# A change to a kernel

A Trainium2 kernel in Tile. Each change is traced through the code before it is run; then its result is given, and at the end why.

## The inputs

From the reference program:

~~~python
D_MODEL = 1024
BATCH = 1
SEQ = 512
DEPTH = 1
N_MIXERS = 4
CHUNK = 64
CONV_K = 5
PLE_DIM = 256
GDN_QK_HEADS = 8
GDN_V_HEADS = 16
GDN_HEAD_DIM = 128
GDN_KEY_WIDTH = GDN_QK_HEADS * GDN_HEAD_DIM
GDN_VAL_WIDTH = GDN_V_HEADS * GDN_HEAD_DIM
GDN_CONV_CH = 2 * GDN_KEY_WIDTH + GDN_VAL_WIDTH
GDN_IN = GDN_CONV_CH + GDN_VAL_WIDTH + 4 * GDN_V_HEADS
M2_D_INNER = 2 * D_MODEL
M2_HEAD_DIM = 64
M2_HEADS = M2_D_INNER // M2_HEAD_DIM
M2_GROUPS = 4
M2_HEADS_PER_GROUP = M2_HEADS // M2_GROUPS
M2_STATE = 128
M2_CONV_CH = M2_D_INNER + 2 * M2_GROUPS * M2_STATE
M2_IN = M2_D_INNER + M2_CONV_CH + 2 * M2_HEADS
HG_EXPAND = 128
HG_HEADS = D_MODEL // HG_EXPAND
HG_WIDTH = HG_HEADS * HG_EXPAND
HG_IN = 5 * HG_WIDTH
GLA_HEADS = 4
GLA_KEY_WIDTH = D_MODEL // 2
GLA_VAL_WIDTH = D_MODEL
GLA_K = GLA_KEY_WIDTH // GLA_HEADS
GLA_V = GLA_VAL_WIDTH // GLA_HEADS
GLA_GATE_RANK = 16
GLA_GATE_TEMP = 16.0
GLA_IN = 2 * GLA_KEY_WIDTH + 2 * GLA_VAL_WIDTH + 2 * GLA_GATE_RANK
~~~

The reference program's inputs, by name, type and shape:

~~~text
x: float32 [1, 512, 1024]
p: float32 [1, 1, 512, 256]
gdn_w_in: float32 [1, 1024, 6208]
gdn_conv_w: float32 [1, 5, 4096]
gdn_a_log: float32 [1, 2, 16]
gdn_dt_bias: float32 [1, 2, 16]
gdn_norm_w: float32 [1, 128]
gdn_w_out: float32 [1, 2048, 1024]
m2_w_in: float32 [0, 1024, 5184]
m2_conv_w: float32 [0, 5, 3072]
m2_conv_b: float32 [0, 3072]
m2_a_log: float32 [0, 2, 32]
m2_dt_bias: float32 [0, 2, 32]
m2_d: float32 [0, 32]
m2_norm_w: float32 [0, 2048]
m2_w_out: float32 [0, 2048, 1024]
hg_w_in: float32 [0, 1024, 5120]
hg_lb_logits: float32 [1, 1024]
hg_norm_w: float32 [0, 128]
hg_w_out: float32 [0, 1024, 1024]
gla_w_in: float32 [0, 1024, 3104]
gla_w_gk: float32 [0, 2, 16, 512]
gla_b_gk: float32 [0, 2, 512]
gla_norm_w: float32 [0, 256]
gla_w_out: float32 [0, 1024, 1024]
ln_g: float32 [1, 2, 1024]
ln_b: float32 [1, 2, 1024]
moe_w_group: float32 [1, 1024, 4]
moe_b_group: float32 [1, 4]
moe_w_router: float32 [1, 1024, 32]
moe_b_router: float32 [1, 32]
moe_w_gate: float32 [1, 4, 8, 1024, 256]
moe_w_up: float32 [1, 4, 8, 1024, 256]
moe_w_down: float32 [1, 4, 8, 256, 1024]
pe_w_gate: float32 [1, 1024, 1024]
pe_w_proj: float32 [1, 256, 1024]
~~~

## The kernel

This version passes the check below. Parts that the changes do not touch are left out, as marked.

~~~python
from contextlib import ExitStack
import concourse.bass as bass
import concourse.tile as tile
from concourse import mybir
from concourse._compat import with_exitstack
F32 = mybir.dt.float32
F32R = mybir.dt.float32r
BF16 = mybir.dt.bfloat16
I32 = mybir.dt.int32
AF = mybir.ActivationFunctionType
OP = mybir.AluOpType
AX = mybir.AxisListType
PSUM = bass.MemoryType.PSUM
P = 128
S = 512
D = 1024
KT = 8
NC_ = 4
NH = 16
NP = 8
ALPHA = 2.0 ** 0.25
EPS = 1e-6
LN_EPS = 1e-5
NEG = -1.0e30
VS = 2
RA = 8
RB = 4
WS = 3
@with_exitstack
def program(ctx: ExitStack, tc: tile.TileContext, a: dict, out: bass.AP, dbg=None):
    nc = tc.nc
    V, A, G, T = nc.vector, nc.scalar, nc.gpsimd, nc.tensor
    consts = ctx.enter_context(tc.tile_pool(name="consts", bufs=1, side="left"))
    psum = ctx.enter_context(tc.tile_pool(name="psum", bufs=2, space=PSUM))
    cst = consts.tile([P, 6, P], F32, name="cst")
    nc.sync.dma_start(cst, a["cst"])
    ident, UI, US, LI, LS, ones = (cst[:, i, :] for i in range(6))
    cvw = consts.tile([P, 32, 5], F32, name="cvw")
    nc.sync.dma_start(cvw, a["conv_w"])
    gdnv = consts.tile([P, 2, 32], F32, name="gdnv")
    nc.sync.dma_start(gdnv[:, 0], a["a_log"].to_broadcast([P, 32]))
    nc.sync.dma_start(gdnv[:, 1], a["dt_bias"].to_broadcast([P, 32]))
    nw = consts.tile([P, 1], F32, name="nw")
    nc.sync.dma_start(nw, a["norm_w"])
    negm = consts.tile([P, 2, P], F32, name="negm")
# ... lines 46 to 48 left out
    big = tl.enter_context(tc.tile_pool(name="big", bufs=1, side="left"))
    wp = tl.enter_context(tc.tile_pool(name="wp", bufs=4, side="left"))
    hd = tr.enter_context(tc.tile_pool(name="hd", bufs=4, side="right"))
    wk = tr.enter_context(tc.tile_pool(name="wk", bufs=2, side="right"))
    dramp = ctx.enter_context(tc.tile_pool(name="dramp", bufs=1, space=bass.MemoryType.DRAM))
    xh = big.tile([P, KT, S], F32R, name="xh")
    xl = big.tile([P, KT, S], F32R, name="xl")
    wab = big.tile([P, KT, 64], F32, name="wab")
    nc.sync.dma_start(wab, a["w_ab"])
    pab = psum.tile([P, NC_, 64], F32, name="pmisc")
    for kt in range(KT):
        xr = wk.tile([P, S], F32, name="cv", bufs=2)
# ... lines 61 to 66 left out
    sm = tr.enter_context(tc.tile_pool(name="sm", bufs=1, side="right"))
    def sq(n, shape=(P, NC_, 32)):
        return sm.tile(list(shape), F32, name=n)
# ... lines 70 to 73 left out
    V.tensor_scalar(beta, beta, 1.0, None, op0=OP.add)
    V.reciprocal(beta, beta)
    tmp4 = wk.tile([P, 4, NC_, 32], F32, name="cv")
    e1, u1, d1, m1 = (tmp4[:, i] for i in range(4))
    A.activation(e1, ax, AF.Abs)
    A.activation(e1, e1, AF.Exp, scale=-1.0)
    V.tensor_scalar(u1, e1, 1.0, None, op0=OP.add)
# ... lines 81 to 83 left out
    V.tensor_scalar(m1, d1, 0.0, None, op0=OP.is_equal)
# ... lines 85 to 89 left out
    V.tensor_scalar(ax, ax, 0.0, None, op0=OP.max)
# ... lines 91 to 98 left out
    pg = psum.tile([P, 3, NC_, 32], F32, name="pmisc")
# ... lines 100 to 104 left out
    gc = sq("gc")
    V.tensor_copy(gc, pg[:, 0])
    ngc = sq("ngc")
    V.tensor_scalar(ngc, gc, -1.0, None, op0=OP.mult)
    ptg = psum.tile([32, NC_, P], F32, name="pmisc")
    for c in range(NC_):
        T.transpose(ptg[:, c], gc[:, c], ident)
    gcT = sm.tile([32, NC_, P], F32, name="gcT")
    V.tensor_copy(gcT, ptg)
    gcd = dramp.tile([32, NC_, P], F32, name="gcd")
    nc.sync.dma_start(gcd, gcT)
    A.activation(egc, pg[:, 0], AF.Exp)
    A.activation(egr, pg[:, 1], AF.Exp)
    A.activation(egl, pg[:, 2], AF.Exp)
    V.tensor_scalar(negc, egc, -1.0, None, op0=OP.mult)
    nq2 = sq("nq2", (P, NC_, NP))
    nk2 = sq("nk2", (P, NC_, NP))
    rk2 = sq("rk2", (P, NC_, NP))
    nk = sq("nk", (P, NC_, NP))
    sc = sq("sc")
    scd = sq("scd")
    mark = {}
    def after(ins, gate):
        if gate is not None:
            tc.add_manual_dep(ins.ins, gate.ins.name, mybir.DependencyInfo(
                mybir.DependencyClass.NoSync, mybir.DependencyReason.DATA), reason="order")
    def project(src, parts, gate=None):
        ps = psum.tile([P, S], F32, name="pin")
        nk_ = len(parts)
        for k0 in range(0, nk_, 4):
            wr = wp.tile([P, 4, P], F32, name="wr", bufs=2)
            nc.sync.dma_start(wr, src[:, k0:k0 + 4])
            wh = wp.tile([P, 4, P], F32R, name="wh")
            A.activation(wh, wr, AF.Copy)
            wl = wp.tile([P, 4, P], F32R, name="wl")
# ... lines 140 to 150 left out
    def inproj(m, gate=None):
        return project(a["w_in"][m], xparts, gate)
    def conv_silu(ps, m, dst):
        y = wk.tile([P, S], F32, name="cv")
        A.activation(y, ps, AF.Copy, scale=cvw[:, m, 2:3])
        for j, (lo, hi) in ((0, (2, 512)), (1, (1, 512)), (3, (0, 511)), (4, (0, 510))):
            V.scalar_tensor_tensor(y[:, lo:hi], ps[:, lo + j - 2:hi + j - 2], cvw[:, m, j:j + 1],
                                   y[:, lo:hi], op0=OP.mult, op1=OP.add)
        A.activation(dst, y, AF.Silu)
    kcm, qcm, ktm, nv, kk, kq = {}, {}, {}, {}, {}, {}
    def do_k(p, gate=None):
        ps = inproj(8 + p, gate)
        kcm[p] = hd.tile([P, S], F32, name="kcm")
        conv_silu(ps, 8 + p, kcm[p])
        pt = psum.tile([P, NC_, P], F32, name="pmisc")
        for c in range(NC_):
            T.transpose(pt[:, c], kcm[p][:, c * P:(c + 1) * P], ident)
        ktm[p] = hd.tile([P, NC_, P], F32, name="ktm")
        A.activation(ktm[p], pt, AF.Copy)
        scr = wk.tile([P, P], F32, name="scr")
# ... lines 171 to 173 left out
        pk = psum.tile([P, NC_, P], F32, name="pmisc")
# ... lines 175 to 177 left out
        kk[p] = hd.tile([P, NC_, P], F32, name="kk", bufs=2)
        A.activation(kk[p], pk, AF.Copy)
    def do_q(p, gate=None):
        ps = inproj(p, gate)
        qcm[p] = hd.tile([P, S], F32, name="qcm")
        conv_silu(ps, p, qcm[p])
        pt = psum.tile([P, NC_, P], F32, name="pmisc")
        for c in range(NC_):
            T.transpose(pt[:, c], qcm[p][:, c * P:(c + 1) * P], ident)
        scr = wk.tile([P, P], F32, name="scr")
        for c in range(NC_):
            A.activation(scr, pt[:, c], AF.Square, accum_out=nq2[:, c, p:p + 1])
        pk = psum.tile([P, NC_, P], F32, name="pmisc")
        for c in range(NC_):
            T.matmul(pk[:, c], kcm[p][:, c * P:(c + 1) * P], qcm[p][:, c * P:(c + 1) * P],
                     start=(c == 0), stop=True, skip_group_check=True)
        kq[p] = hd.tile([P, NC_, P], F32, name="kq", bufs=2)
        A.activation(kq[p], pk, AF.Copy)
    def do_v(h, gate=None):
        ps = inproj(16 + h, gate)
        vc = wk.tile([P, S], F32, name="vc", bufs=1)
        conv_silu(ps, 16 + h, vc)
        pt = psum.tile([P, NC_, P], F32, name="pmisc")
        for c in range(NC_):
            T.transpose(pt[:, c], vc[:, c * P:(c + 1) * P], ident)
        if h % 2 == 0:
            nv[h // 2] = hd.tile([P, NC_, 2, P], F32, name="nv", bufs=3)
        V.tensor_tensor(nv[h // 2][:, :, h % 2], pt,
                        nk[:, :, h // 2:h // 2 + 1].to_broadcast([P, NC_, P]), op=OP.mult)
    def norms(qt):
        ps = slice(2 * qt, 2 * qt + 2)
        V.tensor_scalar(nk2[:, :, ps], nk2[:, :, ps], EPS, None, op0=OP.add)
        V.reciprocal(rk2[:, :, ps], nk2[:, :, ps])
        A.activation(nk[:, :, ps], nk2[:, :, ps], AF.Sqrt)
        for d in range(2):
            for e in range(2):
                hs = slice(16 * d + 4 * qt + e, 16 * d + 4 * qt + 4, 2)
                V.tensor_mul(sc[:, :, hs], beta[:, :, hs], rk2[:, :, ps])
                V.tensor_mul(scd[:, :, hs], sc[:, :, hs], egr[:, :, hs])
    def batch(qt):
        E, AT = {}, {}
        for d in range(2):
            E[d] = ab_pool.tile([P, 16, P], F32, name="E")
            AT[d] = ab_pool.tile([P, 16, P], F32, name="AT")
            u0 = 16 * d + 4 * qt
            for c in range(NC_):
                dc = wk.tile([P, 4, P], F32, name="dc", bufs=3)
                nc.sync.dma_start(dc, gcd[u0:u0 + 4, c, :][None].to_broadcast([P, 4, P]))
                G.tensor_tensor(dc, dc, negm[:, d:d + 1].to_broadcast([P, 4, P]), op=OP.add)
                for u in range(4):
                    A.activation(dc[:, u], dc[:, u], AF.Exp, bias=ngc[:, c, u0 + u:u0 + u + 1])
                for pl in range(2):
                    p = 2 * qt + pl
                    V.tensor_tensor(AT[d][:, 4 * c + 2 * pl:4 * c + 2 * pl + 2], dc[:, 2 * pl:2 * pl + 2],
                                    kq[p][:, c:c + 1].to_broadcast([P, 2, P]), op=OP.mult)
                    for e in range(2):
                        hh = 16 * d + 2 * p + e
                        V.scalar_tensor_tensor(E[d][:, 4 * c + 2 * pl + e], dc[:, 2 * pl + e],
                                               sc[:, c, hh:hh + 1], kk[p][:, c], op0=OP.mult, op1=OP.mult)
        def diag(f):
            for d in range(2):
                for b in range(4):
                    q = 2 * d + b // 2
                    f(d, b, slice(32 * b, 32 * b + 32), slice(32 * q, 32 * q + 32),
                      slice(16 * (b % 2), 16 * (b % 2) + 16))
        Nc = sol.tile([P, 32, 32], F32, name="NE")
        diag(lambda d, b, s, q, u: A.activation(Nc[q, u], E[d][s, :, s], AF.Copy, scale=-1.0))
        X = sol.tile([P, 32, 32], F32, name="YT")
        tmp = sol.tile([P, 16 * 16], F32, name="tmp")
        Ni = Nc.rearrange("p u i -> p i u")
        V.transpose(X[:64], Ni[:64])
        V.transpose(X[64:].rearrange("p a b -> p b a"), Ni[64:])
# ... lines 250 to 256 left out
        Ec = sol.tile([P, 32, 32], F32, name="NE")
        Tc = sol.tile([P, 32, 32], F32, name="Tc")
# ... lines 259 to 264 left out
        T32 = sol.tile([P, 16, 32], F32, name="T32")
        T64 = sol.tile([P, 16, 64], F32, name="T64")
        def back(d, b, s, q, u):
            A.activation(E[d][s, :, s], Ec[q, u], AF.Copy)
            if b % 2 == d:
                V.tensor_copy(T32[s], Tc[q, u])
            if b // 2 == d:
                o = 32 * (b % 2)
                V.tensor_copy(T64[s, :, o:o + 32], Tc[q, u])
                if b % 2 == d:
                    G.memset(T64[s, :, 32 - o:64 - o], 0.0)
        diag(back)
        return E, AT, T32, T64
    def merge(qt, d, Ed, T32, T64):
        def blocks(b):
            f, s = (2 * b, 2 * b + 1) if d == 0 else (2 * b + 1, 2 * b)
            return slice(32 * f, 32 * f + 32), slice(32 * s, 32 * s + 32)
        pq = psum.tile([P, 16, 32], F32, name="ps1")
        Q = wk.tile([P, 16, 32], F32, name="Q")
        for u in range(16):
            for b in range(2):
                f, s = blocks(b)
                i = T.matmul(pq[s, u], Ed[f, u, s], T32[f, u], start=True, stop=True, skip_group_check=True)
                mark.setdefault(("m", qt), i)
        for b in range(2):
            f, s = blocks(b)
            A.activation(Q[s], pq[s], AF.Copy, scale=-1.0)
        pe = psum.tile([P, 16, 32], F32, name="ps2")
        for u in range(16):
            for b in range(2):
                f, s = blocks(b)
                T.matmul(pe[f, u], Q[s, u], Ed[s, u, s], start=True, stop=True, skip_group_check=True)
                if b == d:
                    T.matmul(pe[s, u], Ed[s, u, s], Q[s, u], start=True, stop=True, skip_group_check=True)
        for b in range(2):
            f, s = blocks(b)
            A.activation(Ed[f, :, s], pe[f], AF.Copy)
            if b == d:
                o = f.start % 64
                V.tensor_copy(T64[s, :, o:o + 32], pe[s])
        f, s = (slice(0, 64), slice(64, 128)) if d == 0 else (slice(64, 128), slice(0, 64))
        for n in range(2):
            us = slice(8 * n, 8 * n + 8)
            pq = psum.tile([P, 8, 64], F32, name="ps1")
            Q = wk.tile([P, 8, 64], F32, name="Q")
            for u in range(8):
                T.matmul(pq[s, u], Ed[f, 8 * n + u, s], T64[f, 8 * n + u], start=True, stop=True,
                         skip_group_check=True)
            A.activation(Q[s], pq[s], AF.Copy, scale=-1.0)
            pe = psum.tile([P, 8, 64], F32, name="ps2")
            for u in range(8):
                T.matmul(pe[f, u], Q[s, u], Ed[s, 8 * n + u, s], start=True, stop=True,
                         skip_group_check=True)
            A.activation(Ed[f, us, s], pe[f], AF.Copy)
    oacc = {}
    def scan(qt, E, AT):
        st = {}
        for pl in range(2):
            oacc[2 * qt + pl] = hd.tile([P, NC_, 2, P], F32, name="oacc", bufs=2)
        for n in range(NC_):
            last = n == NC_ - 1
            for pl in range(2):
                for d in range(2):
                    c = n if d == 0 else NC_ - 1 - n
                    fresh = n < 2
                    p = 2 * qt + pl
                    h0 = 16 * d + 2 * p
                    cs = slice(c * P, (c + 1) * P)
                    us = 4 * c + 2 * pl
                    oa = oacc[p][:, c]
                    if n:
                        p1 = psum.tile([P, 2, 2, P], F32, name="ps1")
                        T.matmul(p1[:, 0], kcm[p][:, cs], st[p, d], start=True, stop=True, skip_group_check=True)
                        T.matmul(p1[:, 1], qcm[p][:, cs], st[p, d], start=True, stop=True, skip_group_check=True)
                        r = wk.tile([P, 2, P], F32, name="r", bufs=3)
                        for e in range(2):
                            V.scalar_tensor_tensor(r[:, e], p1[:, 0, e], negc[:, c, h0 + e:h0 + e + 1],
                                                   nv[p][:, c, e], op0=OP.mult, op1=OP.add)
                        for e in range(2):
                            ec = egc[:, c, h0 + e:h0 + e + 1]
                            if fresh:
                                A.activation(oa[:, e], p1[:, 1, e], AF.Copy, scale=ec)
                            else:
                                V.scalar_tensor_tensor(oa[:, e], p1[:, 1, e], ec, oa[:, e], op0=OP.mult, op1=OP.add)
                    else:
                        r = nv[p][:, c]
                    p2 = psum.tile([P, 2, P], F32, name="ps2")
                    for e in range(2):
                        T.matmul(p2[:, e], E[d][:, us + e], r[:, e], start=True, stop=True, skip_group_check=True)
                    w = wk.tile([P, 2, P], F32, name="w", bufs=3)
                    wd = wk.tile([P, 2, P], F32, name="wd", bufs=3)
                    if not last:
                        V.tensor_tensor(wd, p2, scd[:, c, h0:h0 + 2, None].to_broadcast([P, 2, P]), op=OP.mult)
                    for e in range(2):
                        A.activation(w[:, e], p2[:, e], AF.Copy, scale=sc[:, c, h0 + e:h0 + e + 1])
                    if not last:
                        p4 = psum.tile([P, 2, P], F32, name="ps2")
                        T.matmul(p4, ktm[p][:, c], wd, start=True, stop=True)
                        s2 = wk.tile([P, 2, P], F32, name="st", bufs=6)
                        if n:
                            for e in range(2):
                                V.scalar_tensor_tensor(s2[:, e], st[p, d][:, e], egl[:, c, h0 + e:h0 + e + 1],
                                                       p4[:, e], op0=OP.mult, op1=OP.add)
                        else:
                            A.activation(s2, p4, AF.Copy)
                        st[p, d] = s2
                    p3 = psum.tile([P, 2, P], F32, name="ps1")
                    for e in range(2):
                        mark["s", qt] = T.matmul(p3[:, e], AT[d][:, us + e], w[:, e], start=True, stop=True,
                                                 skip_group_check=True)
                    if n == 0:
                        A.activation(oa, p3, AF.Copy)
                    else:
                        V.tensor_add(oa, p3, oa)
    ozd = dramp
    z_dram = [ozd.tile([P, S], F32, name=f"zd{h}") for h in range(NH)]
    oz_dram = [ozd.tile([P, S], F32, name=f"ozd{h}") for h in range(NH)]
    def finish(p, sink=None):
        oa = oacc[p]
        ms = wk.tile([P, NC_, 2], F32, name="ms")
        scr = wk.tile([P, P], F32, name="scr")
        for c in range(NC_):
            for e in range(2):
                V.scalar_tensor_tensor(scr, oa[:, c, e], 1.0, oa[:, c, e], op0=OP.mult, op1=OP.mult,
                                       accum_out=ms[:, c, e:e + 1])
        rq2 = wk.tile([P, NC_, 1], F32, name="rq2")
        V.tensor_scalar(rq2[:, :, 0], nq2[:, :, p], EPS, 1.0 * P, op0=OP.add, op1=OP.mult)
        V.reciprocal(rq2, rq2)
        f = wk.tile([P, NC_, 2], F32, name="ff")
        V.scalar_tensor_tensor(f, ms, 1.0 / P, rq2.to_broadcast([P, NC_, 2]), op0=OP.mult, op1=OP.mult)
        V.tensor_scalar(f, f, EPS, None, op0=OP.add)
        V.reciprocal(f, f)
        V.tensor_tensor(f, f, rq2.to_broadcast([P, NC_, 2]), op=OP.mult)
        A.activation(f, f, AF.Sqrt)
        for e in range(2):
            h = 2 * p + e
            pt = psum.tile([P, NC_, P], F32, name="pmisc")
            for c in range(NC_):
                A.activation(oa[:, c, e], oa[:, c, e], AF.Copy, scale=f[:, c, e:e + 1])
                T.transpose(pt[:, c], oa[:, c, e], ident)
            zs = wk.tile([P, S], F32, name="zs")
            nc.sync.dma_start(zs, z_dram[h])
            V.scalar_tensor_tensor(zs, pt.rearrange("p c t -> p (c t)"), nw, zs, op0=OP.mult, op1=OP.mult)
            if sink is None:
                nc.sync.dma_start(oz_dram[h], zs)
            else:
                oh, ol = sink[e]
                A.activation(oh, zs, AF.Copy)
                V.tensor_tensor(ol, zs, oh.bitcast(F32), op=OP.subtract)
    def do_z(h, gate=None):
        ps = inproj(32 + h, gate)
        zs = wk.tile([P, S], F32, name="zs")
        A.activation(zs, ps, AF.Silu)
        nc.sync.dma_start(z_dram[h], zs)
    ab_pool = tl.enter_context(tc.tile_pool(name="ab_pool", bufs=2, side="left"))
    sol = tl.enter_context(tc.tile_pool(name="sol", bufs=1, side="left"))
    def products(qt, gate=None):
        for p in (2 * qt, 2 * qt + 1):
            do_k(p, gate)
            do_q(p, gate)
        norms(qt)
    products(0)
    zt = list(range(NH))
    xacc_d = dramp.tile([P, NC_, D], F32, name="xacc")
    for qt in range(4):
        E, AT, T32, T64 = batch(qt)
        if qt:
            for p in (2 * qt - 2, 2 * qt - 1):
                finish(p)
        for h in range(4 * qt, 4 * qt + 4):
            do_v(h)
        for d in range(2):
            merge(qt, d, E[d], T32, T64)
        scan(qt, E, AT)
        if qt < 3:
            products(qt + 1)
        for h in zt[:4]:
            do_z(h)
        zt = zt[4:]
        if qt == 3:
            oh8 = big.tile([P, KT, S], F32R, name="xh")
            ol8 = big.tile([P, KT, S], F32R, name="xl")
            ov = [(oh8[:, h], ol8[:, h]) for h in range(8)]
            for n in ("kcm", "qcm", "ktm"):
                ov.append(tuple(hd.tile([P, S], F32R, name=n) for _ in range(2)))
            o2 = hd.tile([P, 2, S], F32R, name="nv", bufs=3)
            ov.append((o2[:, 0], o2[:, 1]))
            for h, (oh, ol) in enumerate(ov):
                o = wk.tile([P, S], F32, name="zs")
# ... lines 454 to 456 left out
            for m in range(8):
                ps = project(a["w_out"][m], ov)
                yc = wk.tile([P, S], F32, name="cv")
                A.activation(yc, ps, AF.Copy)
                pt = psum.tile([P, NC_, P], F32, name="pin")
                for c in range(NC_):
                    T.transpose(pt[:, c], yc[:, c * P:(c + 1) * P], ident)
                xm = wk.tile([P, NC_, P], F32, name="zs")
# ... lines 465 to 468 left out
    per = ctx.enter_context(tc.tile_pool(name="per", bufs=1, side="left", reuse_waits="tile"))
    e0, e1 = ExitStack(), ExitStack()
    p0 = e0.enter_context(tc.tile_pool(name="p0", bufs=1, side="left", reuse_waits="tile"))
    p1 = e1.enter_context(tc.tile_pool(name="p1", bufs=1, side="left", reuse_waits="tile"))
    x1h = per.tile([P, NC_, D], F32R, name="x1h")
    x1l = per.tile([P, NC_, D], F32R, name="x1l")
    ROW = per.tile([P, 272], F32, name="ROW")
    nc.sync.dma_start(ROW, a["rows"].to_broadcast([P, 272]))
    DESC, Q1, IO256 = ROW[:, 0:8], ROW[:, 8:16], ROW[:, 16:272]
    VAL = per.tile([P, 8, 3], F32, name="VAL")
    nc.sync.dma_start(VAL, a["val"])
    x1 = p0.tile([P, NC_, D], F32, name="x1")
    nc.sync.dma_start(x1, xacc_d)
    oh4 = p1.tile([P, 4, S], F32R, name="oh4")
    ol4 = p1.tile([P, 4, S], F32R, name="ol4")
    woh = p1.tile([P, 4, D], F32R, name="woh")
    wol = p1.tile([P, 4, D], F32R, name="wol")
    for h in range(4):
        wr = p1.tile([P, D], F32, name="wor")
# ... lines 488 to 494 left out
    ringA = rA.enter_context(tc.tile_pool(name="ringA", bufs=RA, side="right", reuse_waits="tile"))
    rts = ExitStack()
    rt = rts.enter_context(tc.tile_pool(name="rt", bufs=1, side="right", reuse_waits="tile"))
    x1d = dramp.tile([S, D], F32, name="x1d")
    yd = dramp.tile([2 * S, D], F32, name="yd")
    def layernorm(dst, src, gb, pool):
        bs = pool.tile([P, 2, 6], F32, name="bs", bufs=2)
        for j in range(2):
            V.bn_stats(bs[:, j], src[:, j * 512:(j + 1) * 512])
        mv = pool.tile([P, 2], F32, name="mv", bufs=2)
        V.bn_aggr(mv, bs)
        rs = pool.tile([P, 2], F32, name="rs", bufs=2)
# ... lines 507 to 513 left out
    rx = rxs.enter_context(tc.tile_pool(name="rx", bufs=1, side="right", reuse_waits="tile"))
    lng = rx.tile([P, 2, D], F32, name="lng")
    nc.sync.dma_start(lng, a["ln"][:, 0:2].to_broadcast([P, 2, D]))
    wr = rx.tile([P, KT, 36], F32, name="wr")
    nc.sync.dma_start(wr, a["w_rt"])
    br = rt.tile([P, 1, 36], F32, name="br")
    nc.sync.dma_start(br, a["b_rt"].to_broadcast([P, 1, 36]))
    plg = psum.tile([P, NC_, 36], F32, name="ps2")
    for i, c in enumerate((1, 2, 0, 3)):
        ps = [psum.tile([P, 512], F32, name="ps1" if i % 2 else "pin") for _ in range(2)]
# ... lines 524 to 531 left out
        xT = rx.tile([P, KT, P], F32, name="xT", bufs=2)
        for n in range(2):
            pt = psum.tile([P, 4, P], F32, name="pmisc")
# ... lines 535 to 548 left out
    def rtile(shape, name, dt=F32, pool=None):
        return (pool or rt).tile([P] + list(shape), dt, name=name)
    lg = rtile((NC_, 36), "lg")
    V.tensor_tensor(lg, plg, br.to_broadcast([P, NC_, 36]), op=OP.add)
    gl = lg[:, :, 0:4]
    elog = lg[:, :, 4:36].rearrange("p c (g e) -> p c e g", g=4)
    IO32 = IO256[:, 0:32]
    def first_max(src, n, nm):
        mx = rtile((NC_, 1), "mx" + nm)
        V.tensor_reduce(mx[:, :, 0], src, axis=AX.X, op=OP.max)
        oh = rtile((NC_, n), "oh" + nm)
        V.tensor_tensor(oh, src, mx.to_broadcast([P, NC_, n]), op=OP.is_equal)
        V.tensor_tensor(oh, oh, DESC[:, None, 8 - n:8].to_broadcast([P, NC_, n]), op=OP.mult)
        km = rtile((NC_, 1), "km" + nm)
        V.tensor_reduce(km[:, :, 0], oh, axis=AX.X, op=OP.max)
        V.tensor_tensor(oh, oh, km.to_broadcast([P, NC_, n]), op=OP.is_equal)
        return mx, oh
# ... lines 566 to 569 left out
    V.tensor_reduce(el, et, axis=AX.X, op=OP.add)
# ... lines 571 to 573 left out
    OH = rtile((2, NC_, 32), "OH")
# ... lines 575 to 583 left out
    prk = psum.tile([P, NC_ + 1, 32], F32, name="ps2")
# ... lines 585 to 587 left out
        for cc in range(c):
# ... lines 589 to 594 left out
    V.tensor_scalar(ci, ci, 5, None, op0=OP.arith_shift_right)
# ... lines 596 to 600 left out
    def of_token(tab, nm, tmp):
        r = rtile((2, NC_), nm)
        V.tensor_tensor(tmp, OH, tab[:, None].to_broadcast([P, 2, NC_, 32]), op=OP.mult)
        V.tensor_reduce(r, tmp, axis=AX.X, op=OP.add)
        return r
# ... lines 606 to 628 left out
    V.scalar_tensor_tensor(sel, b_, 3.0, tpre, op0=OP.add, op1=OP.add)
    dsel = rtile((2, NC_), "dsel")
    V.tensor_sub(dsel, tg, sel)
    V.scalar_tensor_tensor(dsel, b_, 0.0, dsel, op0=OP.is_equal, op1=OP.mult)
    V.tensor_add(sel, sel, dsel)
    main = rtile((2, NC_), "main")
    V.tensor_scalar(main, sel, 8.0, None, op0=OP.is_lt)
    sl = rtile((2, NC_), "sl")
    V.scalar_tensor_tensor(sl, sel, 32.0, u_, op0=OP.mult, op1=OP.add)
    gid = rtile((2, NC_), "gid")
    V.scalar_tensor_tensor(gid, tq, 256.0, sl, op0=OP.mult, op1=OP.add)
    V.scalar_tensor_tensor(gid, gid, 1.0, main, op0=OP.add, op1=OP.mult)
    sq_ = per.tile([P, 8, 8], F32, name="sq_")
# ... lines 642 to 648 left out
    V.tensor_reduce(jr, jf, axis=AX.X, op=OP.add)
    jsel = per.tile([P, 8, 4], I32, name="jsel")
# ... lines 651 to 653 left out
    V.tensor_tensor(ge, gl, gm.to_broadcast([P, NC_, 4]), op=OP.subtract)
# ... lines 655 to 661 left out
    V.scalar_tensor_tensor(den, e2, 1.0, gp, op0=OP.add, op1=OP.mult)
    V.reciprocal(cw[:, 0], den[:, :, 0])
    V.tensor_mul(cw[:, 1], cw[:, 0], e2[:, :, 0])
    def table(hot, cols, nm):
# ... lines 666 to 668 left out
        ip = psum.tile([P, 3, 16], F32, name="ps2")
# ... lines 670 to 675 left out
        if nm == "o":
            gi = per.tile([P, 16], I32, name="gidx")
# ... lines 678 to 681 left out
        V.scalar_tensor_tensor(gf, yf, 1.0e5, gf, op0=OP.mult, op1=OP.add)
        yi = per.tile([P, 16], I32, name="yidx" + nm)
        V.tensor_scalar(yi, gf, -512.0, None, op0=OP.add)
        return (gi if nm == "o" else None), yi
    def flat(t):
        return t.rearrange("p k c -> p (k c)")
    def table_main():
        sec = rtile((2, NC_), "sec")
        V.tensor_scalar(sec, sel, 4.0, None, op0=OP.is_ge)
# ... lines 691 to 693 left out
        V.scalar_tensor_tensor(col, tq, 2.0, sec, op0=OP.mult, op1=OP.add)
        V.scalar_tensor_tensor(col, col, 1.0, main, op0=OP.add, op1=OP.mult)
# ... lines 696 to 703 left out
    NL = 16
    def table_over():
        lim = rtile((1, 32), "lim")
        V.tensor_scalar(lim, pre, -32.0, 160.0, op0=OP.mult, op1=OP.add)
        V.tensor_scalar(lim, lim, 32.0, None, op0=OP.max)
# ... lines 709 to 711 left out
        V.tensor_scalar(nbi, nb, 0.0, 127.0, op0=OP.max, op1=OP.add)
        V.tensor_scalar(nbi, nbi, 7, None, op0=OP.arith_shift_right)
# ... lines 714 to 724 left out
        ntot = per.tile([P, 1], I32, name="ntot")
# ... lines 726 to 733 left out
        V.tensor_reduce(ef, le, axis=AX.X, op=OP.add)
        ei = rtile((NL,), "ei", I32)
        V.tensor_copy(ei, ef)
        elist = per.tile([P, 2, NL], I32, name="elist")
# ... lines 738 to 746 left out
        of = rtile((2, 2, NC_), "of")
# ... lines 748 to 757 left out
    pj_d = dramp.tile([P, NC_, D], F32, name="pjd")
    with tc.tile_pool(name="pjp", bufs=1, side="left", reuse_waits="tile") as pjp:
        pT = pjp.tile([P, 2, S], F32, name="pT")
        nc.sync.dma_start(pT, a["pT"])
        wpj = pjp.tile([P, 2, D], F32, name="wpj")
        nc.sync.dma_start(wpj, a["pe_p"])
        for c in range(NC_):
            pj = pjp.tile([P, D], F32, name="pj", bufs=2)
            for n in range(2):
                ps = psum.tile([P, 512], F32, name="pin")
# ... lines 768 to 774 left out
    ringB = t2.enter_context(tc.tile_pool(name="ringB", bufs=RB, side="left", reuse_waits="tile"))
    ek = t2.enter_context(tc.tile_pool(name="ek", bufs=2, side="left", reuse_waits="tile"))
    ET = mybir.EngineType
    ROLE = (ET.DVE, ET.DVE, ET.DVE, ET.Activation)
    def select(q):
        At = ek.tile([P, NC_, 256], F32R, name="At", bufs=1)
        for c in range(NC_):
            a0 = ek.tile([P, 256], F32, name="a0", bufs=1)
            V.tensor_scalar(a0, IO256, sq_[:, q, c:c + 1], None, op0=OP.is_equal)
            V.scalar_tensor_tensor(At[:, c], IO256, sq_[:, q, 4 + c:5 + c], a0, op0=OP.is_equal, op1=OP.add)
        xgT = ek.tile([P, KT, 256], F32, name="xgT")
        for k2 in range(4):
            pt = psum.tile([P, 2, 256], F32, name="pmisc")
# ... lines 788 to 795 left out
    def stage(w, js):
        ws = ek.tile([P, 4, 512], F32, name="ws", bufs=WS)
        for p in range(4):
            src = w[:, bass.ds(js[p], 1)]
            if ROLE[p] == ET.DVE:
                V.tensor_copy(ws[:, p:p + 1], src)
            else:
                A.activation(ws[:, p:p + 1], src, AF.Copy)
        return ws
    def quad(ps, l, w, first, last):
        for j in range(4):
            T.matmul(ps[32 * j:32 * j + 32], l[:, 32 * j:32 * j + 32], w[:, j], start=first, stop=last,
                     skip_group_check=True)
    def hidden(pg, pool):
        h = pool.tile([P, 256], F32, name="h")
        A.activation(h, pg[:, 0:256], AF.Silu)
        V.tensor_mul(h, h, pg[:, 256:512])
        pt = psum.tile([P, 2, P], F32, name="pmisc")
        for f in range(2):
            T.transpose(pt[:, f], h[:, f * P:(f + 1) * P], ident)
        hT = pool.tile([P, 2, P], F32, name="hT", bufs=4)
        V.tensor_copy(hT, pt)
        return hT
    def scatter(y, iy):
        nc.gpsimd.indirect_dma_start(out=yd[:, :], out_offset=bass.IndirectOffsetOnAxis(ap=iy, axis=0),
                                     in_=y, in_offset=None, bounds_check=2 * S - 1, oob_is_err=False)
    xgT = select(0)
    yidx = table_main()
    for q in range(8):
        js = [nc.values_load(jsel[0:1, q, p:p + 1], engines=[ROLE[p]], min_val=0, max_val=3) for p in range(4)]
        pg = [psum.tile([P, 512], F32, name="ps1" if q % 2 else "pin") for _ in range(2)]
        for kt in range(KT):
            w = ringA.tile([P, 4, 512], F32, name="w")
# ... lines 829 to 837 left out
        y = [ek.tile([P, D], F32, name="y", bufs=2) for _ in range(2)]
        for n in range(2):
            py = [psum.tile([P, 512], F32, name="ps2") for _ in range(2)]
            for f in range(2):
                w = ringB.tile([P, 4, 512], F32, name="w")
# ... lines 843 to 850 left out
    pw = ctx.enter_context(tc.tile_pool(name="pw", bufs=1, side="right", reuse_waits="tile"))
    wgh = pw.tile([P, KT, D], F32R, name="wgh")
    wgl = pw.tile([P, KT, D], F32R, name="wgl")
    for kt in range(KT):
        w = pw.tile([P, D], F32, name="wgr", bufs=2)
# ... lines 856 to 859 left out
    with tc.tile_pool(name="ovp", bufs=2, side="left", reuse_waits="tile") as vp:
        nv_ = nc.values_load(ntot[0:1, 0:1], min_val=0, max_val=NL)
        with tc.For_i(0, nv_, 1) as i:
            q = nc.values_load(elist[0:1, 0, bass.ds(i, 1)], min_val=0, max_val=7)
            j = nc.values_load(elist[0:1, 1, bass.ds(i, 1)], min_val=0, max_val=3)
            ii = vp.tile([P, 2], I32, name="ii", bufs=1)
            V.tensor_copy(ii[:, 0:1], gidx[:, bass.ds(i, 1)])
            V.tensor_copy(ii[:, 1:2], oidx[:, bass.ds(i, 1)])
            xg = vp.tile([P, D], F32, name="xg", bufs=1)
            nc.gpsimd.indirect_dma_start(out=xg, out_offset=None, in_=x1d[:, :],
                                         in_offset=bass.IndirectOffsetOnAxis(ap=ii[:, 0:1], axis=0))
            xgT = vp.tile([P, KT, P], F32, name="xgT", bufs=1)
            for n in range(2):
                pt = psum.tile([P, 4, P], F32, name="pmisc")
# ... lines 874 to 876 left out
            pg = psum.tile([P, 512], F32, name="pin")
            for kt in range(KT):
                w = vp.tile([P, 1, 512], F32, name="w", bufs=4)
# ... lines 880 to 882 left out
            y = vp.tile([P, D], F32, name="y", bufs=1)
            for n in range(2):
                py = psum.tile([P, 512], F32, name="ps2")
                for f in range(2):
                    w = vp.tile([P, 1, 512], F32, name="w", bufs=4)
# ... lines 888 to 892 left out
    pp = ctx.enter_context(tc.tile_pool(name="pp", bufs=2, side="left", reuse_waits="tile"))
    lng2 = pp.tile([P, 2, D], F32, name="lng", bufs=1)
    nc.sync.dma_start(lng2, a["ln"][:, 2:4].to_broadcast([P, 2, D]))
    for c in range(NC_):
        xr = pp.tile([P, D], F32, name="xr")
        nc.sync.dma_start(xr, x1d[c * P:(c + 1) * P, :])
        pj = pp.tile([P, D], F32, name="pj")
        nc.sync.dma_start(pj, pj_d[:, c])
        ys = pp.tile([P, 2, D], F32, name="ys")
        for k in range(2):
            nc.sync.dma_start(ys[:, k], yd[k * S + c * P:k * S + (c + 1) * P, :])
        x2 = pp.tile([P, D], F32, name="x2")
        V.tensor_scalar(x2, xr, ALPHA, None, op0=OP.mult)
# ... lines 906 to 908 left out
        xh2 = pp.tile([P, KT, P], F32R, name="xh2")
        xl2 = pp.tile([P, KT, P], F32R, name="xl2")
        for n in range(2):
            pt = psum.tile([P, 4, P], F32, name="pmisc")
# ... lines 913 to 917 left out
        for n in range(2):
            ns = slice(512 * n, 512 * n + 512)
            pg = psum.tile([P, 512], F32, name="pin")
# ... lines 921 to 924 left out
            sg = pp.tile([P, 512], F32, name="sg")
# ... lines 926 to 969 left out
def kernel(**inputs):
    import concourse.bacc as bacc
    from concourse.bass_utils import run_bass_kernel_spmd
    nc = bacc.Bacc("TRN2", target_bir_lowering=False, num_devices=1)
    arrays = {f"in_{k}": v for k, v in host_inputs(inputs).items()}
    aps = {k[3:]: nc.dram_tensor(k, v.shape, mybir.dt.from_np(v.dtype), kind="ExternalInput").ap()
           for k, v in arrays.items()}
    out = nc.dram_tensor("out_0", (S, D), F32, kind="ExternalOutput").ap()
    with tile.TileContext(nc, schedule_with_timeline_sim=True) as tc:
        program(tc, aps, out)
    r = run_bass_kernel_spmd(nc, [arrays], core_ids=[0])
    return r.results[0]["out_0"].reshape(1, S, D)
~~~

## The check

Each version is built for the chip and then run in the instruction-level simulator with its race detector on. The run must end, and the outputs must be finite and agree with the reference within bounds. A version can fail by a data race, a semaphore race, a deadlock, NaN or inf, wrong values, a read of memory that it has not written, or a refusal by the build. The simulator fills memory that was never written with NaN and refuses most reads of bytes that still belong to an earlier tile. Tile gives a tile its slot at its first write; tiles of one tag take their slots in the order in which the code first writes them, while other ready work may be reordered; a deadlock over slots is found when the kernel is built. The race detector takes semaphore waits and drains, with what follows from them, as order. Queue order serves between TensorE's matmuls and transposes, except in the row-tile case below; on another engine it does not order a compute instruction's write after an earlier compute instruction's read, whatever the distance. It also counts as data races, when nothing orders them, two engines on one PSUM bank and 32-partition quadrant, reads included; two matmuls from different row tiles of one tiling mode into one bank and quadrant; and two Pool instructions in which different Q7 cores both read or both write the same 16 partitions, the cores being counted from each operand's start partition. A wait on an engine's compute instruction covers its earlier compute instructions. Most reads of SBUF or PSUM bytes last written under another tensor's name are refused, padding included.

## Change 1, to the kernel above

~~~diff
--- before.py
+++ after.py
@@ -53,7 +53,7 @@
     dramp = ctx.enter_context(tc.tile_pool(name="dramp", bufs=1, space=bass.MemoryType.DRAM))
     xh = big.tile([P, KT, S], F32R, name="xh")
     xl = big.tile([P, KT, S], F32R, name="xl")
-    wab = big.tile([P, KT, 64], F32, name="wab")
+    wab = wp.tile([P, KT, 64], F32, name="wr", bufs=2)
     nc.sync.dma_start(wab, a["w_ab"])
     pab = psum.tile([P, NC_, 64], F32, name="pmisc")
     for kt in range(KT):
@@ -109,7 +109,7 @@
     ptg = psum.tile([32, NC_, P], F32, name="pmisc")
     for c in range(NC_):
         T.transpose(ptg[:, c], gc[:, c], ident)
-    gcT = sm.tile([32, NC_, P], F32, name="gcT")
+    gcT = wk.tile([32, NC_, P], F32, name="cv")
     V.tensor_copy(gcT, ptg)
     gcd = dramp.tile([32, NC_, P], F32, name="gcd")
     nc.sync.dma_start(gcd, gcT)
@@ -117,6 +117,17 @@
     A.activation(egr, pg[:, 1], AF.Exp)
     A.activation(egl, pg[:, 2], AF.Exp)
     V.tensor_scalar(negc, egc, -1.0, None, op0=OP.mult)
+    def diag(f):
+        for d in range(2):
+            for b in range(4):
+                q = 2 * d + b // 2
+                f(d, b % 2, slice(32 * b, 32 * b + 32), slice(32 * q, 32 * q + 32))
+    gcj = sm.tile([P, 16, NC_, 2], F32, name="gcj")
+    diag(lambda d, w, s, q: V.tensor_copy(gcj[q, :, :, w], gc[s, :, 16 * d:16 * d + 16].rearrange("p c h -> p h c")))
+    negb = sm.tile([P, 1, 32], F32, name="negb")
+    for q in range(4):
+        s = slice(32 * q, 32 * q + 32)
+        V.tensor_copy(negb[s, 0], negm[s, q // 2, s])
     nq2 = sq("nq2", (P, NC_, NP))
     nk2 = sq("nk2", (P, NC_, NP))
     rk2 = sq("rk2", (P, NC_, NP))
@@ -214,34 +225,30 @@
                 hs = slice(16 * d + 4 * qt + e, 16 * d + 4 * qt + 4, 2)
                 V.tensor_mul(sc[:, :, hs], beta[:, :, hs], rk2[:, :, ps])
                 V.tensor_mul(scd[:, :, hs], sc[:, :, hs], egr[:, :, hs])
-    def batch(qt):
-        E, AT = {}, {}
-        for d in range(2):
-            E[d] = ab_pool.tile([P, 16, P], F32, name="E")
-            AT[d] = ab_pool.tile([P, 16, P], F32, name="AT")
-            u0 = 16 * d + 4 * qt
-            for c in range(NC_):
-                dc = wk.tile([P, 4, P], F32, name="dc", bufs=3)
-                nc.sync.dma_start(dc, gcd[u0:u0 + 4, c, :][None].to_broadcast([P, 4, P]))
-                G.tensor_tensor(dc, dc, negm[:, d:d + 1].to_broadcast([P, 4, P]), op=OP.add)
-                for u in range(4):
-                    A.activation(dc[:, u], dc[:, u], AF.Exp, bias=ngc[:, c, u0 + u:u0 + u + 1])
-                for pl in range(2):
-                    p = 2 * qt + pl
-                    V.tensor_tensor(AT[d][:, 4 * c + 2 * pl:4 * c + 2 * pl + 2], dc[:, 2 * pl:2 * pl + 2],
-                                    kq[p][:, c:c + 1].to_broadcast([P, 2, P]), op=OP.mult)
-                    for e in range(2):
-                        hh = 16 * d + 2 * p + e
-                        V.scalar_tensor_tensor(E[d][:, 4 * c + 2 * pl + e], dc[:, 2 * pl + e],
-                                               sc[:, c, hh:hh + 1], kk[p][:, c], op0=OP.mult, op1=OP.mult)
-        def diag(f):
-            for d in range(2):
-                for b in range(4):
-                    q = 2 * d + b // 2
-                    f(d, b, slice(32 * b, 32 * b + 32), slice(32 * q, 32 * q + 32),
-                      slice(16 * (b % 2), 16 * (b % 2) + 16))
+    def solve(qt):
         Nc = sol.tile([P, 32, 32], F32, name="NE")
-        diag(lambda d, b, s, q, u: A.activation(Nc[q, u], E[d][s, :, s], AF.Copy, scale=-1.0))
+        for q in range(4):
+            u0, t0 = 16 * (q // 2) + 4 * qt, 64 * (q % 2)
+            nc.sync.dma_start(Nc[32 * q:32 * q + 32].rearrange("p (h c w) i -> p h c (w i)", h=4, c=4),
+                              gcd[u0:u0 + 4, :, t0:t0 + 64][None].to_broadcast([32, 4, NC_, 64]))
+        kkc = sol.tile([P, 2, NC_, 2, 32], F32, name="kkc")
+        nsc = sol.tile([P, 4, NC_, 2], F32, name="nsc")
+        def gather(d, w, s, q):
+            for pl in range(2):
+                G.tensor_copy(kkc[q, pl, :, w], kk[2 * qt + pl][s, :, s])
+            G.tensor_scalar(nsc[q, :, :, w], sc[s, :, 16 * d + 4 * qt:16 * d + 4 * qt + 4]
+                            .rearrange("p c h -> p h c"), -1.0, None, op0=OP.mult)
+        diag(gather)
+        G.tensor_tensor(Nc, Nc, gcj[:, 4 * qt:4 * qt + 4].rearrange("p h c w -> p (h c w)")[:, :, None]
+                        .to_broadcast([P, 32, 32]), op=OP.subtract)
+        G.tensor_tensor(Nc, Nc, negb.to_broadcast([P, 32, 32]), op=OP.add)
+        A.activation(Nc, Nc, AF.Exp)
+        for pl in range(2):
+            N2 = Nc[:, 16 * pl:16 * pl + 16].rearrange("p (e c w) i -> p e (c w i)", e=2, c=4)
+            V.tensor_tensor(N2, N2, kkc[:, pl:pl + 1].rearrange("p o c w i -> p o (c w i)").to_broadcast([P, 2, 256]),
+                            op=OP.mult)
+        V.tensor_tensor(Nc, Nc, nsc.rearrange("p h c w -> p (h c w)")[:, :, None].to_broadcast([P, 32, 32]),
+                        op=OP.mult)
         X = sol.tile([P, 32, 32], F32, name="YT")
         tmp = sol.tile([P, 16 * 16], F32, name="tmp")
         Ni = Nc.rearrange("p u i -> p i u")
@@ -262,66 +269,102 @@
         V.transpose(Ei[64:], Xt[64:])
         V.transpose(Ti[:64], Xt[:64])
         V.transpose(Ti[64:], X[64:])
-        T32 = sol.tile([P, 16, 32], F32, name="T32")
-        T64 = sol.tile([P, 16, 64], F32, name="T64")
-        def back(d, b, s, q, u):
-            A.activation(E[d][s, :, s], Ec[q, u], AF.Copy)
+        T32 = sol.tile([P, NC_, 4, 32], F32, name="T32")
+        T64 = sol.tile([P, NC_, 4, 64], F32, name="T64")
+        def back(d, w, s, q):
+            b = s.start // 32
+            src = Tc[q].rearrange("p (h c w) i -> p w c h i", h=4, c=4)[:, w]
             if b % 2 == d:
-                V.tensor_copy(T32[s], Tc[q, u])
+                V.tensor_copy(T32[s], src)
             if b // 2 == d:
-                o = 32 * (b % 2)
-                V.tensor_copy(T64[s, :, o:o + 32], Tc[q, u])
-                if b % 2 == d:
-                    G.memset(T64[s, :, 32 - o:64 - o], 0.0)
+                o = 32 * w
+                V.tensor_copy(T64[s, :, :, o:o + 32], src)
+                if w == d:
+                    G.memset(T64[s, :, :, 32 - o:64 - o], 0.0)
         diag(back)
-        return E, AT, T32, T64
-    def merge(qt, d, Ed, T32, T64):
-        def blocks(b):
+        return Ec, T32, T64
+    def build(qt, hf, Ec, T32, T64):
+        E = ab_pool.tile([P, 16, P], F32, name="E")
+        AT = ab_pool.tile([P, 16, P], F32, name="AT")
+        c0 = (2 * hf, 2 - 2 * hf)
+        for d in range(2):
+            u0 = 16 * d + 4 * qt
+            for cc in range(2):
+                c = c0[d] + cc
+                dc = wk.tile([P, 4, P], F32, name="dc", bufs=3)
+                nc.sync.dma_start(dc, gcd[u0:u0 + 4, c, :][None].to_broadcast([P, 4, P]))
+                G.tensor_tensor(dc, dc, negm[:, d:d + 1].to_broadcast([P, 4, P]), op=OP.add)
+                for u in range(4):
+                    A.activation(dc[:, u], dc[:, u], AF.Exp, bias=ngc[:, c, u0 + u:u0 + u + 1])
+                for pl in range(2):
+                    p = 2 * qt + pl
+                    k = 8 * d + 4 * cc + 2 * pl
+                    V.tensor_tensor(AT[:, k:k + 2], dc[:, 2 * pl:2 * pl + 2],
+                                    kq[p][:, c:c + 1].to_broadcast([P, 2, P]), op=OP.mult)
+                    for e in range(2):
+                        hh = 16 * d + 2 * p + e
+                        V.scalar_tensor_tensor(E[:, k + e], dc[:, 2 * pl + e],
+                                               sc[:, c, hh:hh + 1], kk[p][:, c], op0=OP.mult, op1=OP.mult)
+        def back(d, w, s, q):
+            src = Ec[q].rearrange("p (h c w) i -> p w c h i", h=4, c=4)[:, w, c0[d]:c0[d] + 2]
+            A.activation(E[s, 8 * d:8 * d + 8, s].rearrange("p (c h) i -> p c h i", c=2), src, AF.Copy)
+        diag(back)
+        def blocks(d, b):
             f, s = (2 * b, 2 * b + 1) if d == 0 else (2 * b + 1, 2 * b)
             return slice(32 * f, 32 * f + 32), slice(32 * s, 32 * s + 32)
         pq = psum.tile([P, 16, 32], F32, name="ps1")
         Q = wk.tile([P, 16, 32], F32, name="Q")
-        for u in range(16):
+        for d in range(2):
+            for u in range(8):
+                for b in range(2):
+                    f, s = blocks(d, b)
+                    T.matmul(pq[s, 8 * d + u], E[f, 8 * d + u, s], T32[f, c0[d] + u // 4, u % 4],
+                             start=True, stop=True, skip_group_check=True)
+        for d in range(2):
+            ds = slice(8 * d, 8 * d + 8)
             for b in range(2):
-                f, s = blocks(b)
-                i = T.matmul(pq[s, u], Ed[f, u, s], T32[f, u], start=True, stop=True, skip_group_check=True)
-                mark.setdefault(("m", qt), i)
-        for b in range(2):
-            f, s = blocks(b)
-            A.activation(Q[s], pq[s], AF.Copy, scale=-1.0)
+                f, s = blocks(d, b)
+                A.activation(Q[s, ds], pq[s, ds], AF.Copy, scale=-1.0)
         pe = psum.tile([P, 16, 32], F32, name="ps2")
-        for u in range(16):
+        pt = psum.tile([P, 16, 32], F32, name="ps1")
+        for d in range(2):
+            for u in range(8 * d, 8 * d + 8):
+                for b in range(2):
+                    f, s = blocks(d, b)
+                    T.matmul(pe[f, u], Q[s, u], E[s, u, s], start=True, stop=True, skip_group_check=True)
+                    if b == d:
+                        T.matmul(pt[s, u], E[s, u, s], Q[s, u], start=True, stop=True, skip_group_check=True)
+        for d in range(2):
+            ds = slice(8 * d, 8 * d + 8)
             for b in range(2):
-                f, s = blocks(b)
-                T.matmul(pe[f, u], Q[s, u], Ed[s, u, s], start=True, stop=True, skip_group_check=True)
+                f, s = blocks(d, b)
+                A.activation(E[f, ds, s], pe[f, ds], AF.Copy)
                 if b == d:
-                    T.matmul(pe[s, u], Ed[s, u, s], Q[s, u], start=True, stop=True, skip_group_check=True)
-        for b in range(2):
-            f, s = blocks(b)
-            A.activation(Ed[f, :, s], pe[f], AF.Copy)
-            if b == d:
-                o = f.start % 64
-                V.tensor_copy(T64[s, :, o:o + 32], pe[s])
-        f, s = (slice(0, 64), slice(64, 128)) if d == 0 else (slice(64, 128), slice(0, 64))
-        for n in range(2):
-            us = slice(8 * n, 8 * n + 8)
-            pq = psum.tile([P, 8, 64], F32, name="ps1")
-            Q = wk.tile([P, 8, 64], F32, name="Q")
+                    o = f.start % 64
+                    V.tensor_copy(T64[s, c0[d]:c0[d] + 2, :, o:o + 32],
+                                  pt[s, ds].rearrange("p (c h) i -> p c h i", c=2))
+        fs = ((slice(0, 64), slice(64, 128)), (slice(64, 128), slice(0, 64)))
+        pq = psum.tile([P, 8, 64], F32, name="ps1")
+        Q = wk.tile([P, 8, 64], F32, name="Q")
+        for d, (f, s) in enumerate(fs):
             for u in range(8):
-                T.matmul(pq[s, u], Ed[f, 8 * n + u, s], T64[f, 8 * n + u], start=True, stop=True,
+                T.matmul(pq[s, u], E[f, 8 * d + u, s], T64[f, c0[d] + u // 4, u % 4], start=True, stop=True,
                          skip_group_check=True)
-            A.activation(Q[s], pq[s], AF.Copy, scale=-1.0)
-            pe = psum.tile([P, 8, 64], F32, name="ps2")
+        A.activation(Q, pq, AF.Copy, scale=-1.0)
+        pe = psum.tile([P, 8, 64], F32, name="ps2")
+        for d, (f, s) in enumerate(fs):
             for u in range(8):
-                T.matmul(pe[f, u], Q[s, u], Ed[s, 8 * n + u, s], start=True, stop=True,
-                         skip_group_check=True)
-            A.activation(Ed[f, us, s], pe[f], AF.Copy)
+                T.matmul(pe[f, u], Q[s, u], E[s, 8 * d + u, s], start=True, stop=True, skip_group_check=True)
+        for d, (f, s) in enumerate(fs):
+            A.activation(E[f, 8 * d:8 * d + 8, s], pe[f], AF.Copy)
+        return E, AT
     oacc = {}
-    def scan(qt, E, AT):
-        st = {}
-        for pl in range(2):
-            oacc[2 * qt + pl] = hd.tile([P, NC_, 2, P], F32, name="oacc", bufs=2)
-        for n in range(NC_):
+    st = {}
+    def steps(qt, hf, E, AT):
+        if hf == 0:
+            for pl in range(2):
+                oacc[2 * qt + pl] = hd.tile([P, NC_, 2, P], F32, name="oacc", bufs=2)
+        for n in (2 * hf, 2 * hf + 1):
             last = n == NC_ - 1
             for pl in range(2):
                 for d in range(2):
@@ -330,7 +373,7 @@
                     p = 2 * qt + pl
                     h0 = 16 * d + 2 * p
                     cs = slice(c * P, (c + 1) * P)
-                    us = 4 * c + 2 * pl
+                    us = 8 * d + 4 * (c % 2) + 2 * pl
                     oa = oacc[p][:, c]
                     if n:
                         p1 = psum.tile([P, 2, 2, P], F32, name="ps1")
@@ -350,7 +393,7 @@
                         r = nv[p][:, c]
                     p2 = psum.tile([P, 2, P], F32, name="ps2")
                     for e in range(2):
-                        T.matmul(p2[:, e], E[d][:, us + e], r[:, e], start=True, stop=True, skip_group_check=True)
+                        T.matmul(p2[:, e], E[:, us + e], r[:, e], start=True, stop=True, skip_group_check=True)
                     w = wk.tile([P, 2, P], F32, name="w", bufs=3)
                     wd = wk.tile([P, 2, P], F32, name="wd", bufs=3)
                     if not last:
@@ -370,8 +413,7 @@
                         st[p, d] = s2
                     p3 = psum.tile([P, 2, P], F32, name="ps1")
                     for e in range(2):
-                        mark["s", qt] = T.matmul(p3[:, e], AT[d][:, us + e], w[:, e], start=True, stop=True,
-                                                 skip_group_check=True)
+                        T.matmul(p3[:, e], AT[:, us + e], w[:, e], start=True, stop=True, skip_group_check=True)
                     if n == 0:
                         A.activation(oa, p3, AF.Copy)
                     else:
@@ -424,23 +466,27 @@
             do_q(p, gate)
         norms(qt)
     products(0)
-    zt = list(range(NH))
+    sv = solve(0)
+    for h in range(4):
+        do_v(h)
+    eA = build(0, 0, *sv)
     xacc_d = dramp.tile([P, NC_, D], F32, name="xacc")
     for qt in range(4):
-        E, AT, T32, T64 = batch(qt)
-        if qt:
-            for p in (2 * qt - 2, 2 * qt - 1):
-                finish(p)
-        for h in range(4 * qt, 4 * qt + 4):
-            do_v(h)
-        for d in range(2):
-            merge(qt, d, E[d], T32, T64)
-        scan(qt, E, AT)
+        eB = build(qt, 1, *sv)
+        steps(qt, 0, *eA)
         if qt < 3:
             products(qt + 1)
-        for h in zt[:4]:
+        steps(qt, 1, *eB)
+        if qt < 3:
+            sv = solve(qt + 1)
+            for h in range(4 * qt + 4, 4 * qt + 8):
+                do_v(h)
+            eA = build(qt + 1, 0, *sv)
+        for h in range(4 * qt, 4 * qt + 4):
             do_z(h)
-        zt = zt[4:]
+        if qt < 3:
+            for p in (2 * qt, 2 * qt + 1):
+                finish(p)
         if qt == 3:
             oh8 = big.tile([P, KT, S], F32R, name="xh")
             ol8 = big.tile([P, KT, S], F32R, name="xl")
~~~

### Trace

1. Hunks in order.
- `wab` moves from `big` to `wp`, tag `wr`, bufs=2.
- `gcT` moves from `sm` to `wk`, tag `cv`.
- New `diag`, `gcj` [P,16,4,2], `negb` [P,1,32]: VectorE copies across quadrants.
- `batch` becomes `solve`: `Nc` by DMA from `gcd`, new `kkc`, `nsc` written by GpSimd; `T32`, `T64` become 4-D.
- `merge` becomes `build(qt, hf)`: one `E`, one `AT` per call, both directions in shared `pq`, `pe`, `pt` (tags `ps1`, `ps2`).
- `scan` becomes `steps`, two values of `n` per call, `st` shared, new `us`.
- Main loop reordered; touches slots of `kcm`, `nv`, `oacc`, `st`, `E`, `AT`.

2. `wab` and `gcT`. `wab` is 8·64·4 = 2048 B, equal to `wr` [P,4,P] fp32. Its readers (left out) feed `pab` before any `project`, so the third `wr` tile only waits for them. `gcT` is 4·128·4 = 2048 B, the size of `cv`; it is read once by the DMA into `gcd` and released. Both close.

3. Indices. `gcj[q,h,c,w]` = `gc[32b+j, c, 16d+h]` with b = 2(q%2)+w. The `Nc` DMA takes tokens t0 = 64(q%2), 64 wide, as (w i): block 2(q%2)+w. They match. `negm[s, q // 2, s]` gives the diagonal block for d = q//2. In `steps`, d=0, hf=1: c = 2,3, c0 = 2, cc = c%2; d=1, hf=0: c = 3,2, c0 = 2, cc = 1,0; d=1, hf=1: c = 1,0, c0 = 0. `us` equals `k` in each case. The solver lines are left out.

4. GpSimd `gather`. `G.tensor_copy(kkc[q, pl, :, w], kk[2 * qt + pl][s, :, s])`, with s = block b, q = 2d + b//2. For d=0: (s,q) start partitions are (0,0), (32,0), (64,32), (96,32); for d=1: (0,64), (32,64), (64,96), (96,96). The Trainium skill, GPSIMD Engine Reference, gives core k the partitions 16k..16k+15 for ordinary compute; whether an input and output with different starts is accepted, it does not say. Do two Pool instructions put different cores on the same 16 partitions? Counted from each operand's start, every operand begins at core 0. Writes: `kkc[q]` for w=0 and w=1 start at the same partition, so the same cores. Reads: `kk[s]` for d=0 and d=1 start alike, and `sc[s]` too. `negm` is read full width by every Pool reader. On `Nc`, the two Pool instructions are both full width. On `T64`, `G.memset` hits s = block 0 for d=0 and block 3 for d=1, disjoint. Within each of these tensors no mismatch is found; accesses to different tensors are not compared here. A build refusal of the partition shift stays possible.

5. Slots over the new loop.
- `kcm`, `qcm`, `ktm` (4): `products(qt+1)` makes 4 live; group qt+2 follows `steps(qt, 1)` in code. Enough.
- `kk`, `kq` (2): last readers are in `build(qt, 1)`, written before `products(qt + 1)` and independent of it.
- `E`, `AT` (2): eA and eB; `build(qt+1, 0)` needs eA freed by `steps(qt, 0)`.
- `nv` (3): pair qt+1 is written after `steps(qt, 1)`, which needs nothing from it.
- `oacc` (2): freed by `finish`, which needs `z_dram` from `do_z` of the same qt, placed just before.
- `st` (6): four live plus two.
- `NE` (1): `Ec` is read by both builds, then `Nc` of the next solve.
- `ps1` (2) in `build`: `pq` is freed by the `Q` copies; `pt` takes the other slot; the second `pq` follows.
No cycle appears.

6. 32×32 stage, `pq`. It is [P,16,32] fp32 = 2048 B, one bank. Row tile is the start of `f`, output quadrant is `s`. d=0: (row 0 → quadrant 1), (row 64 → quadrant 3), columns u = 0..7. d=1: b=0 gives f = block 1, s = block 0; b=1 gives f = 3, s = 2: (row 32 → quadrant 0), (row 96 → quadrant 2). Four row tiles, four quadrants: each quadrant has a single row tile.

7. `pe` and `pt`. `T.matmul(pe[f, u], Q[s, u], E[s, u, s])`: d=0 writes quadrants 0, 2 from rows 32, 96; d=1 writes quadrants 1, 3 from rows 0, 64. Distinct again. `pt[s, u]` with b == d: d=0 writes quadrant 1 from row 32; d=1, b=1 writes quadrant 2 from row 64. Had these stayed in `pe`, quadrant 1 would have seen rows 0 and 32; the separate tile `pt = psum.tile(..., name="ps1")` removes that. ScalarE reads only `pe`, VectorE only `pt`. The Trainium skill, PSUM — Partial Sum Buffer, quotes the vendor that different row tiles cannot use one bank at once, yet measures the collision per bank × quadrant, which is also the unit of the check.

8. 64×64 stage. `pq[s, u]`: d=0 rows 0..63 → partitions 64..127; d=1 rows 64..127 → partitions 0..63. Disjoint quadrants; all 128 partitions × 8 × 64 are written before `A.activation(Q, pq, ...)` reads them whole. `pe[f, u]` mirrors this. What about slot reuse across tiles? The second `pq` reuses the first `pq`'s bank after ScalarE readers, which waited on those matmuls. In `ps2`, `pe` follows a tile evacuated by ScalarE or VectorE, so the order runs through semaphores.

9. Written before read.
- `T32[f]`: d=0 reads blocks 0, 2, d=1 blocks 1, 3; `b % 2 == d` writes exactly those, all c.
- `T64[f]` for d=0, partitions 0..63: block 0 gets columns 0:32 plus memset 32:64; block 1 gets 32:64 in `back` and 0:32 in `build` (s = 1, o = 0) for chunks c0..c0+1, the chunks then read. For d=1: block 2 gets 0:32, then 32:64 (f = 3, o = 96%64 = 32); block 3 gets 32:64 plus memset 0:32.
- `Q[s, u]` is read at the (s, ds) pairs written.
- `kkc`, `nsc`, `gcj`: every q, w is covered by `diag`.
- `sc` for group qt is written by `norms(qt)` before `solve(qt)`.
- `nv` precedes `steps(0, 0)`.

10. VectorE neighbours. New two-input SBUF ops (`N2`/`kkc`, `Nc`/`nsc`) and the rewritten `dc`/`kq` and `dc`/`kk` ones all start at partition 0. The shifted copies have a single input. Access patterns carry at most three free dims. The `Nc` DMA rearranges only free dims on the SBUF side.

11. Space per partition. Removed: `wab` 2048, `gcT` 2048. Added: `gcj` 512, `negb` 128, `kkc` 2048, `nsc` 128 = 2816. `E`/`AT` remain 2×8 KiB each. Net −1280 B. PSUM tags and sizes are unchanged.

12. Weighing. No fault is certain. The possible ones, in order met: a build refusal of the partition-shifted GpSimd ops in `gather`; a race report on those Pool instructions; a row-tile conflict in `build`. The riskiest printed access is two directions in one bank, closed by `blocks(d, b)` giving one row tile per quadrant and by the separate `pt`. The forecast is a pass, with the GpSimd shift as the main residual risk.

Verdict before the run: it passes the check (chance of passing: 66 in 100).

### Result

The version passed the check.

## Why change 1 passed

A near version failed with a data race:

~~~text
PsumBankConflict: PSUM bank conflict (core 0): PE WRITE(ps2_960) and the earlier PE WRITE(ps2_960) both use PSUM bank 6, partitions 32-63, and nothing orders them: the earlier instruction is PE instruction #385 and engine PE is only synchronized with PE instructions through #362. PSUM collision: two Tensor Engine matmuls from different row tiles (stationary operands at SBUF partitions 32 and 0, tiling mode 32x32) write the same PSUM bank quadrant (partitions 32-63 and 32-63) without ordering. The PE array runs different row tiles of one tiling mode concurrently; on trn2 this is NRT error 1004 (PSUM_COLLISION) at 4 or more fp32 columns per matmul and silently wrong sums at 1-2 columns.
[cut]
~~~

From that version to this one:

~~~diff
--- before.py
+++ after.py
@@ -327,4 +327,5 @@
                 A.activation(Q[s, ds], pq[s, ds], AF.Copy, scale=-1.0)
         pe = psum.tile([P, 16, 32], F32, name="ps2")
+        pt = psum.tile([P, 16, 32], F32, name="ps1")
         for d in range(2):
             for u in range(8 * d, 8 * d + 8):
@@ -333,5 +334,5 @@
                     T.matmul(pe[f, u], Q[s, u], E[s, u, s], start=True, stop=True, skip_group_check=True)
                     if b == d:
-                        T.matmul(pe[s, u], E[s, u, s], Q[s, u], start=True, stop=True, skip_group_check=True)
+                        T.matmul(pt[s, u], E[s, u, s], Q[s, u], start=True, stop=True, skip_group_check=True)
         for d in range(2):
             ds = slice(8 * d, 8 * d + 8)
@@ -342,5 +343,5 @@
                     o = f.start % 64
                     V.tensor_copy(T64[s, c0[d]:c0[d] + 2, :, o:o + 32],
-                                  pe[s, ds].rearrange("p (c h) i -> p c h i", c=2))
+                                  pt[s, ds].rearrange("p (c h) i -> p c h i", c=2))
         fs = ((slice(0, 64), slice(64, 128)), (slice(64, 128), slice(0, 64)))
         pq = psum.tile([P, 8, 64], F32, name="ps1")
~~~

The exposed place is the 32×32 stage of `build`, where both directions now share one [P,16,32] fp32 tile, 2048 B, one bank. The deciding rule is in the message and in the Trainium skill, PSUM — Partial Sum Buffer: matmuls from different row tiles of one tiling mode must not write one bank × quadrant unordered, even at disjoint columns.

In the near version `pe` took both products. For d=0, b=0, `T.matmul(pe[s, u], E[s, u, s], Q[s, u], ...)` has its stationary operand at partition 32 and writes partitions 32-63. For d=1, b=0, `T.matmul(pe[f, u], Q[s, u], ...)` has it at partition 0 and writes partitions 32-63. These are the message's rows 32 and 0. Each matmul writes 32 columns, above the 4 at which the message gives error 1004.

`pt = psum.tile([P, 16, 32], F32, name="ps1")` separates them. `pe` quadrants 0, 1, 2, 3 take rows 32, 0, 96, 64; `pt` quadrants 1, 2 take rows 32, 64. In the original `merge` a `pe` held one direction, so for d=0 rows 32, 96, 32 went to quadrants 0, 2, 1.

The skill page also quotes the vendor's stricter per-bank wording; the message uses the quadrant. On the chip: not run.

The trace in hindsight. Step 7 decided it: "Had these stayed in `pe`, quadrant 1 would have seen rows 0 and 32" is the pair in the near version's message. Quadrant 2 likewise took rows 96 and 64 in the near version; the printed part of the message does not report that pair. Step 2 rested on left-out readers of `wab`, step 3 on left-out solver lines, and step 4 left the partition-shifted GpSimd copies in `gather` open. The pass settles, for the build and the simulator, that these copies are accepted, that no Pool race is reported and that the slot counts of step 5 suffice. It settles nothing about those copies on the chip.

To carry over. When a change merges two sets of 32×32 tiled matmuls into one PSUM tile, tabulate the stationary operand's start partition against the output quadrant for every matmul into that bank. A quadrant with two row tiles and nothing that orders them collides even at disjoint columns.
